# A change to a kernel

A Trainium2 kernel in raw Bass. Each change is traced through the code before it is run; then its result is given, and at the end why.

## The inputs

From the reference program:

~~~python
D_MODEL = 1024
BATCH = 1
SEQ = 256
DEPTH = 2
GRID_W = 64
D_GROUP = 256
N_GROUPS = 4
D_MIX = N_GROUPS * D_GROUP
HEAD_DIM = 64
CONV_A_WIDTH = 31
CONV_B_WIDTH = 3
SWA_Q_HEADS = D_GROUP // HEAD_DIM
SWA_KV_HEADS = 2
SWA_WINDOW = 128
SWA_BLOCK = 128
NA_HEADS = D_GROUP // HEAD_DIM
NA_KH_MAX = 8
NA_KW = 16
ROPE_THETA = 10000.0
EPS = 1e-6
NEG_INF = -1e30
SPLIT_SIZES = (
    D_GROUP, D_GROUP, D_GROUP,
    D_GROUP, D_GROUP, D_GROUP, D_GROUP,
    SWA_Q_HEADS * HEAD_DIM, SWA_KV_HEADS * HEAD_DIM,
    SWA_KV_HEADS * HEAD_DIM, D_GROUP,
    NA_HEADS * HEAD_DIM, NA_HEADS * HEAD_DIM,
    NA_HEADS * HEAD_DIM, D_GROUP,
)
D_IN = sum(SPLIT_SIZES)
D_MIX_2 = D_MODEL
FOX_WIDTH = D_MIX_2 // 4
DIL_WIDTH = D_MIX_2 // 4
HGRN_WIDTH = D_MIX_2 // 2
FOX_HEADS = FOX_WIDTH // HEAD_DIM
DIL_HEADS = DIL_WIDTH // HEAD_DIM
HGRN_EXPAND = 128
HGRN_HEADS = HGRN_WIDTH // HGRN_EXPAND
HGRN_VDIM = HGRN_WIDTH // HGRN_HEADS
HGRN_FDIM = HGRN_HEADS * HGRN_EXPAND
def setup_inputs(seed=0):
    out = dict(first_inputs(seed))
    for name, value in second_inputs(seed + 1).items():
        if name != "x":
            out[name + "_2"] = value
    return out
def setup_inputs(seed=0):
    import zlib
    import numpy as np
    out = dict(_drawn_inputs(seed))
    spreads = {}
    factors = {'conv_a_b': 4.641,
     'ln_a_g': 3.039,
     'ln_a_b': 8.0,
     'swa_sink': 8.0,
     'na_rpb': 5.955,
     'ffn1_norm_2': 4.644,
     'mix_norm_2': 4.104,
     'hgrn_lower_bounds_2': 31.968,
     'hgrn_out_norm_2': 22.678,
     'ffn2_norm_2': 5.581,
     'final_norm_2': 8.283}
    for name, (base, spread) in spreads.items():
        noise = np.random.default_rng([zlib.crc32(name.encode()), seed]).standard_normal(out[name].shape)
        drawn = base * np.exp(spread * noise) if base else spread * noise
        out[name] = jnp.asarray(drawn.astype(out[name].dtype))
    for name, factor in factors.items():
        out[name] = (out[name] * factor).astype(out[name].dtype)
    return out
~~~

## The kernel

This version passes the check below. Parts that the changes do not touch are left out, as marked.

~~~python
from contextlib import ExitStack
import numpy as np
import concourse.bass as bass
from concourse import mybir
F32 = mybir.dt.float32
F32R = mybir.dt.float32r
I32 = mybir.dt.int32
U8 = mybir.dt.uint8
ACT = mybir.ActivationFunctionType
ALU = mybir.AluOpType
X = mybir.AxisListType.X
P = 128
D = 1024
S = 256
KT = D // P
NT = S // P
DEPTH = 2
G = 256
HD = 64
NH = 4
TAPS_A = 31
TAPS_B = 3
PAD_A = TAPS_A // 2
GRID_W = 64
GRID_ROWS = S // GRID_W
RPB_ROWS = 15
RPB_COLS = 31
NA_KW = 16
F = 2816
FT = F // P
RING = 3
EPS = 1e-6
NEG = -1e30
SCALE = HD ** -0.5
LB_FLOOR = 1e-30
LN_SPLIT = 2.0 ** -60
LN_HALF = float(np.log(0.5))
COLS_1 = {n: i * G for i, n in enumerate(
    ["a_u", "a_v", "a_z", "b_b", "b_c", "b_x", "b_z", "c_q", "c_kv", "c_z", "d_q", "d_k", "d_v", "d_z"])}
ORDER_1 = ["a_u", "a_v", "c_q", "c_kv", "d_q", "d_k", "d_v", "c_z", "d_z", "b_c", "b_x", "b_b", "b_z", "a_z"]
WOUT_1 = [2, 3, 1, 0]
FF_COL = 3 * G
COLS_2 = {"fq": 0, "fk": G, "fv": 2 * G, "dq": 3 * G + 4, "dk": 4 * G + 4, "dv": 5 * G + 4}
for _i, _n in enumerate(["hq0", "hq1", "hf0", "hf1", "hi0", "hi1", "hg0", "hg1"]):
    COLS_2[_n] = 6 * G + 4 + _i * G
ORDER_2 = ["hf0", "hf1", "hq0", "hq1", "fq", "fk", "dq", "dk", "fv", "dv", "hi0", "hi1", "hg0", "hg1"]
WOUT_2 = [0, 1, 2, 3]
NPROJ = 14
NWOUT = 4
LAYER_1 = NPROJ + NWOUT
FFN = FT + FT // 2
LAYER_2 = 2 * FFN + NPROJ + NWOUT
BASE_2 = DEPTH * LAYER_1
SLOTS = BASE_2 + DEPTH * LAYER_2
FFN_TURNS = (FT // 2 - 1) // 2
DVE_TAPS_AT = {2: 3, 3: 3, 4: 2, 5: 2, 6: 3, 8: 2, 9: 2, 10: 2, 11: 1}
DVE_TAPS = sum(DVE_TAPS_AT.values())
PROD_RING = 5
CHUNKS = [4, 4, 4, 5, 5, 5, 5, 5, 4]
POOL_TAPS = [(1, j) for j in range(TAPS_A)] + [(0, j) for j in range(DVE_TAPS, TAPS_A)]
TAP_PRODS = len(POOL_TAPS) - 1
PRODS = TAP_PRODS + 4
assert sum(CHUNKS) == TAP_PRODS
GATES_1 = 5
GATES_2 = 4
SC_1, SC_2 = 7, 7
LV_2 = 5
HORDER = [0, 2, 1, 3]
AUX_1 = 9
AUX_ORDER_2 = (["gate", "diag0", "diag1"]
               + [f"{kind}{i}" for i in range(6, 13) for kind in ("level", "turn", "out")
                  if kind == "level" or (kind == "turn" and i in (7, 8)) or (kind == "out" and i >= 9)]
               + ["flip", "cross", "ho0", "ho1", "hn0", "hn1"])
AUX_2 = len(AUX_ORDER_2)
AUX_IX_2 = {n: i for i, n in enumerate(AUX_ORDER_2)}
NORMS = DEPTH + 3 * DEPTH
GAINS = NORMS + 2
PROJ_2 = 2 * FT + NPROJ
PJ_OF = [l * NPROJ for l in range(DEPTH)]
for _l in range(DEPTH):
    PJ_OF += [DEPTH * NPROJ + _l * PROJ_2 + _q for _q in (0, FT, FT + NPROJ)]
LAST_ORDER = [0, 2, 1, 3]
A_CW, A_CB, A_LG, A_LB, A_BW, A_ROWS = 0, 62, 64, 66, 68, 74
B_HN, B_LB, B_ROWS = 0, 4, 8
B_A, B_L1M, B_C1, B_KS, B_ALL = 8, 12, 16, 20, 24
C_ID, C_ROT1, C_SWAP, C_ROT2, C_COS, C_SIN, C_SWA, C_FOX, C_DIL, C_FREQ, C_FXB, NCONST = (
    0, 128, 256, 384, 512, 768, 1024, 1536, 2048, 2560, 2562, 2574)
FXR = 16
FX_TMP, FX_HI, FX_SIGN, FX_ONE, FX_SCALE, FX_BIAS = 0, 1, 2, 3, 4, 8
LEVELS = 7
DIAGONAL, UPPER, MASKS = LEVELS, LEVELS + 1, LEVELS + 2
LEVEL_AT = [2 * KT, 2 * KT - 1, 2 * KT - 2, 2 * KT - 3, 2 * KT - 4, 2 * KT - 5, 2 * KT - 6]
FLIP_AT, CROSS_AT = 3, 10
def constants():
    c = np.zeros((P, NCONST + P), np.float32)
    c[np.arange(P), NCONST + P - 1 - np.arange(P)] = 1.0
    c[:, C_ID:C_ID + P] = np.eye(P)
    for i in range(P):
        d = i % HD
        if d < HD // 2:
            c[i + HD // 2, C_ROT1 + i] = -1.0
        else:
            c[i - HD // 2, C_ROT1 + i] = 1.0
        c[(i + HD) % P, C_SWAP + i] = 1.0
        if d < 8:
            c[i + 8, C_ROT2 + i] = -1.0
        elif d < 16:
            c[i - 8, C_ROT2 + i] = 1.0
    inv = (np.float32(10000.0) ** (-np.arange(0, HD, 2, dtype=np.float32) / np.float32(HD))).astype(np.float32)
    ang = (np.arange(S, dtype=np.float32)[None, :] * inv[np.arange(P) % (HD // 2)][:, None]).astype(np.float32)
    c[:, C_COS:C_COS + S] = np.cos(ang)
    c[:, C_SIN:C_SIN + S] = np.sin(ang)
    f2 = (np.float32(500000.0) ** (-np.arange(0, 16, 2, dtype=np.float32) / np.float32(16))).astype(np.float32)
    d = np.arange(P) % HD
    c[:, C_FREQ] = np.where(d < 16, f2[d % 8], 0.0)
    q = np.arange(S)[:, None]
    k = np.arange(S)[None, :]
    swa = np.where(np.abs(k - q) <= 128, 0.0, NEG)
    causal = np.where(k <= q, 0.0, NEG)
    rel = q - k
    times = ((rel >= 0) & (rel <= 128)).astype(int) + ((rel >= 0) & (rel % 4 == 0)) + ((rel >= 0) & (rel % 16 == 0))
    dil = np.where(times > 0, np.log(np.maximum(times, 1)), NEG)
    for at, m in ((C_SWA, swa), (C_FOX, causal), (C_DIL, dil)):
        c[:, at:at + NT * S] = m.reshape(NT, P, S).transpose(1, 0, 2).reshape(P, NT * S)
    for part in range(4):
        for h in range(NH):
            r = c[part * NH + h]
            r[C_FXB + FX_TMP] = 8.0 if part % 2 else 0.0
            r[C_FXB + FX_HI] = -1.0 if part % 2 else 1.0
            r[C_FXB + FX_SIGN] = -1.0 if part < 2 else 0.0
            r[C_FXB + FX_ONE] = 0.0 if part < 2 else 1.0
            r[C_FXB + FX_SCALE + h] = 0.0 if part < 2 else 1.0
            r[C_FXB + FX_BIAS + h] = 1.0 if part < 2 else 0.0
    m = np.zeros((P, MASKS, P), np.uint8)
    s = np.arange(P)[:, None]
    t = np.arange(P)[None, :]
    for lv in range(LEVELS):
        h = 1 << lv
        m[:, lv] = (s // (2 * h) == t // (2 * h)) & (s // h % 2 != t // h % 2)
    m[:, DIAGONAL] = s == t
    m[:, UPPER] = s < t
    return c, m
def stacks_kernel(nc, a, out):
    with ExitStack() as ctx:
        def sb(name, shape, dt=F32):
            return ctx.enter_context(nc.sbuf_tensor(name, shape, dt))
        def psum(name, shape):
            return ctx.enter_context(nc.psum_tensor(name, shape, F32))
        def sem(name):
            return ctx.enter_context(nc.semaphore(name))
        w_raw = sb("w_raw", [P, RING, 2048])
        w_hi = sb("w_hi", [P, RING, 2048], F32R)
        w_lo = sb("w_lo", [P, RING, 2048], F32R)
        x = sb("x", [P, NT, D])
        h_both = sb("h_both", [P, KT, 2, S], F32R)
        h_hi, h_lo = h_both[:, :, 0, :], h_both[:, :, 1, :]
        y_hi = sb("y_hi", [P, KT, S], F32R)
        y_lo = sb("y_lo", [P, KT, S], F32R)
        proj = sb("proj", [P, NPROJ, 2 * S])
        probs = sb("probs", [P, 2, NH * S])
        xn = probs[:].rearrange("p t d -> p (t d)").rearrange("p (t d) -> p t d", t=NT)
        pT = sb("pT", [P, 2 * NH * P])
        inv_rows = sb("inv_rows", [P, 2, 2 * P])
        tmp = sb("tmp", [P, 2 * S])
        y_f = sb("y_f", [P, 2 * S])
        tanh = sb("tanh", [P, 2 * S])
        kc = sb("kc", [P, 2, S])
        work = sb("work", [P, 4, D])
        at_in = sb("at_in", [P, 2, NH, P])
        at_x = sb("at_x", [P, NH, P])
        cst = sb("cst", [P, NCONST])
        masks = sb("masks", [P, MASKS, P], U8)
        cos2 = sb("cos2", [P, S])
        sin2 = sb("sin2", [P, S])
        gain = pT
        rows = sb("rows", [P, 4, P])
        gT = sb("gT", [P, GAINS * KT])
        row_scale = sb("row_scale", [P, S])
        parA_all = sb("parA_all", [P, DEPTH, A_ROWS])
        parB_all = sb("parB_all", [P, DEPTH, B_ALL])
        sink_all = sb("sink_all", [P, DEPTH * NH])
        sink_of = sb("sink_of", [P, DEPTH, NH])
        foxb_all = sb("foxb_all", [FXR, DEPTH])
        wff_all = sb("wff_all", [P, DEPTH, KT * NH])
        wff_hi, wff_lo = y_lo[:, 5, 0:KT * FXR], y_lo[:, 6, 0:KT * FXR]
        small = sb("small", [P, 64])
        ss, ms, rstd, rstd_2 = small[:, 0:2], small[:, 2:4], small[:, 4:6], small[:, 6:8]
        neg_max, row_sum, row_inv = small[:, 8:16], small[:, 16:24], small[:, 24:32]
        sink_e = small[:, 32:36]
        ss_2, ms_2 = small[:, 60:62], small[:, 62:64]
        hss, hms, hrs = small[:, 36:44], small[:, 44:52], small[:, 52:60]
        minus_half = sb("minus_half", [P, 8])
        fz = sb("fz", [P, PROD_RING, S])
        fox_l, fox_r = y_hi[0:FXR, 4:8, :], y_lo[0:FXR, 4, :]
        ffz, ffs = kc[0:FXR, 0, :], kc[0:FXR, 1, :]
        ffm = at_x[0:FXR, 0:2, :].rearrange("p a b -> p (a b)")
        bound = probs[:, 0, :]
        fxb = cst[0:FXR, C_FXB:C_FXB + 12]
        bn_raw = sb("bn_raw", [P, NT, 6])
        bn = sb("bn", [P, NT, 2])
        ln_rstd = sb("ln_rstd", [P, NT])
        wk = work[:].rearrange("p a b -> p (a b)")
        na_bias = wk[:, 0:2048].rearrange("p (t h k) -> p t h k", t=NT, h=NH)
        WA = S + 2 * PAD_A
        conv_in = wk[:, 2048:2048 + 2 * WA].rearrange("p (c w) -> p c w", c=2)
        o1 = 2048 + 2 * WA
        conv_acc = wk[:, o1:o1 + 2 * S].rearrange("p (c w) -> p c w", c=2)
        o2 = o1 + 2 * S
        WB = S + 2
        cb_in = wk[:, o2:o2 + 2 * WB].rearrange("p (c w) -> p c w", c=2)
        x_gain = wk[:, 2048:4096].rearrange("p (t d) -> p t d", t=NT)
        tmp_act = [wk[:, q * 2 * S:(q + 1) * 2 * S] for q in range(2)]
        tmp_cross = [wk[:, 1024 + q * 2 * S:1024 + (q + 1) * 2 * S] for q in range(2)]
        fwd, rev, xq, ex = work[:, 0, :], work[:, 1, :], work[:, 2, :], work[:, 3, :]
        ident = cst[:, C_ID:C_ID + P]
        rot1 = cst[:, C_ROT1:C_ROT1 + P]
        swap = cst[:, C_SWAP:C_SWAP + P]
        rot2 = cst[:, C_ROT2:C_ROT2 + P]
        padded = y_f[0:DEPTH * NH * RPB_ROWS, 0:2 * P].rearrange("n (a c) -> n a c", a=2)
        flip = rows[:, 3, :]
        pos_i = rows[:, 0:2, :].rearrange("p a b -> p (a b)").bitcast(I32)
        ROWS, TABLES, CONSTS = 16 * 2, 16 * 2, 16 * 6
        wide = psum("wide", [P, 4, 512])
        pj, mix, aux = wide[:, 0:2, :], wide[:, 2, :], wide[:, 3, :]
        big = psum("big", [P, 4, 512])
        scratch = nc.dram_tensor("rpb_rows", (DEPTH * NH * RPB_ROWS, 2, P), F32)
        shifted = nc.dram_tensor("rpb_shifted", (DEPTH * NH * RPB_ROWS, GRID_W, GRID_W), F32).ap()
        raw_in = [sem(f"raw_in{r}") for r in range(RING)]
        hi_ready = sem("hi_ready")
        lo_ready = sem("lo_ready")
        slot_done = sem("slot_done")
        pj_read = [sem("pj_read_even"), sem("pj_read_odd")]
        x_in = [sem("x_in_left"), sem("x_in_right")]
        ident_in, gain_rows_in = sem("ident_in"), sem("gain_rows_in")
        rows_in, table_in, const_in = sem("rows_in"), sem("table_in"), sem("const_in")
        w_half = [sem(f"w_half_{i}{half}") for i in range(2) for half in "ab"]
        first_hi, first_lo = sem("first_hi"), sem("first_lo")
        gains_T, sink_ready = sem("gains_T"), sem("sink_ready")
        rpb_a, rpb_b, rpb_s = sem("rpb_a"), sem("rpb_b"), sem("rpb_s")
        gain_in = sem("gain_in")
        bias_in = sem("bias_in")
        par_T = sem("par_T")
        par_ready = sem("par_ready")
        dve_chain = sem("dve_chain")
        act_chain = sem("act_chain")
        pool_chain = sem("pool_chain")
        setup_act, setup_dve = sem("setup_act"), sem("setup_dve")
        angles_ready, sines_ready = sem("angles_ready"), sem("sines_ready")
        x_block = sem("x_block")
        x_gained = sem("x_gained")
        gT_ready = sem("gT_ready")
        rb_written, rb_ready = sem("rb_written"), sem("rb_ready")
        cross_ready, scaled_ready = sem("cross_ready"), sem("scaled_ready")
        silu_ready = sem("silu_ready")
        ss_ready = sem("ss_ready")
        rstd_ready = sem("rstd_ready")
        xT_ready = sem("xT_ready")
        hhi_ready = sem("hhi_ready")
        h_ready = sem("h_ready")
        acc_done = sem("acc_done")
        sc_written, sc_read = sem("sc_written"), sem("sc_read")
        probs_max, probs_exp = sem("probs_max"), sem("probs_exp")
        pt_written, pt_read = sem("pt_written"), sem("pt_read")
        mix_written, mix_read = sem("mix_written"), sem("mix_read")
        aux_written, aux_read = sem("aux_written"), sem("aux_read")
        yc_ready, yd_ready, yb_ready, ya_ready = sem("yc_ready"), sem("yd_ready"), sem("yb_ready"), sem("ya_ready")
        tanh_ready = sem("tanh_ready")
        gate_done = sem("gate_done")
# ... lines 269 to 294 left out
        def causal_keys(u):
            return P if u % 2 == 0 else S
        def gain_row(n):
            return n if n < DEPTH else n + 1
        def rms_count(n):
            return n if n < DEPTH else n + 1
        def gain_of(n, kt):
            at = gain_row(n) * KT + kt
            return gT[:, at:at + 1]
        def x_turned(kt):
            return big[:, kt // 2, (kt % 2) * S:(kt % 2 + 1) * S]
        def evacuated(q):
            return pj_read[q % 2], q // 2 + 1
        def rows_of(w, l):
            return w.rearrange("l (k p) c -> p l k c", p=P)[:, l]
# ... lines 310 to 312 left out
            def load(base, i, first, second):
                r = i % RING
                sp.wait_ge(lo_ready, base + i + 1)
                sp.sem_inc(sp_step, 1)
                for dst, src in (first, second):
                    sp.dma_start(dst, src).then_inc(raw_in[r], 16)
# ... lines 319 to 328 left out
            def relative_bias(l, s_):
                for r in range(GRID_ROWS):
                    src = shifted.rearrange("n c k -> c n k")[
                        :, bass.ds(l * (NH * RPB_ROWS) + (HORDER[s_] * RPB_ROWS + 7 - r), GRID_ROWS), :]
                    dst = na_bias[(r % 2) * GRID_W:(r % 2 + 1) * GRID_W, r // 2, s_, :]
                    sp.dma_start(dst.rearrange("p (a b) -> p a b", b=GRID_W), src).then_inc(bias_in, 16)
# ... lines 335 to 350 left out
                def gate_up(b, i, col):
                    dst = w_raw[:, i % RING, :].rearrange("p (k c) -> p k c", k=KT)
                    load(b, i, (dst[:, :, 0:P], rows_of(wg, l)[:, :, bass.ds(col, P)]),
                         (dst[:, :, P:G], rows_of(wu, l)[:, :, bass.ds(col, P)]))
                def down(b, i, tile):
                    dst = w_raw[:, i % RING, :].rearrange("p (k c) -> p k c", k=2)
                    src = wd.rearrange("l (k p) c -> p l k c", p=P)[:, l]
                    load(b, i, (dst[:, 0:1], src[:, bass.ds(tile, 1)]), (dst[:, 1:2], src[:, bass.ds(tile + 1, 1)]))
# ... lines 359 to 384 left out
        def _(act):
            links = [0]
            def link(ins):
                links[0] += 1
                ins.then_inc(act_chain, 1)
                act.wait_ge(act_chain, links[0])
            def relink():
                act.sem_clear(act_chain)
                links[0] = 0
            def round_hi(base, base3, i):
                r = i % RING
                act.wait_ge(raw_in[r], (base3 + i // RING) * 32 + 32)
                act.wait_ge(slot_done, base + i + 1)
                nc.scalar.activation(w_hi[:, r, :], w_raw[:, r, :], ACT.Copy).then_inc(hi_ready, 1)
            def square(t):
                nc.scalar.activation(xn[:, t, :], x[:, t, :], ACT.Square,
                                     accum_out=ss[:, t:t + 1]).then_inc(ss_ready, 1)
            def square_gained(t):
                act.wait_ge(ss_ready, (DEPTH + 1) * 2)
                act.wait_ge(x_gained, t + 1)
                nc.scalar.activation(xn[:, t, :], x_gain[:, t, :], ACT.Square,
                                     accum_out=ss_2[:, t:t + 1]).then_inc(ss_ready, 1)
            def normed_x(t):
                act.wait_ge(rstd_ready, DEPTH * 2 + t + 1)
                nc.scalar.activation(x[:, t, :], x_gain[:, t, :], ACT.Copy, scale=rstd[:, t:t + 1])
# ... lines 410 to 422 left out
            def spread_rows(n):
                act.wait_ge(rb_written, n + 1)
                nc.scalar.activation(row_scale[:], big[:, 0, 0:S], ACT.Copy).then_inc(rb_ready, 1)
            def copy_out(base, i, p, q):
                act.wait_ge(slot_done, base + i + 4)
                for t in range(NT):
                    ins = nc.scalar.activation(proj[:, p, t * S:(t + 1) * S], pj[:, p % 2, t * S:(t + 1) * S], ACT.Copy,
                                               scale=rstd[:, t:t + 1])
                ins.then_inc(evacuated(q)[0], 1)
            def gate_tanh(p, g):
                act.wait_ge(gate_done, g + 1)
                nc.scalar.activation(tanh[:], proj[:, p, :], ACT.Tanh, scale=0.5).then_inc(tanh_ready, 1)
# ... lines 435 to 444 left out
            def tap_products(l, k0, k1):
                act.wait_ge(conv_src, l + 1)
                for k in range(k0, k1):
                    c, j = POOL_TAPS[k + 1]
                    into_ring(l * PRODS + k, conv_in[:, c, j:j + S], parA_all[:, l, A_CW + 2 * j + c:A_CW + 2 * j + c + 1])
            def into_ring(n, src, w):
                if n >= PROD_RING:
                    act.wait_ge(prod_used, n - PROD_RING + 1)
                nc.scalar.activation(fz[:, n % PROD_RING, :], src, ACT.Copy, scale=w).then_inc(prod_full, 1)
            def inverse_copy(u, written):
                act.wait_ge(aux_written, written)
                nc.scalar.activation(inv_rows[:, u % 2, :], aux[:, 0:2 * P], ACT.Copy).then_inc(aux_read, 1)
            def second_key(l):
                act.wait_ge(aux_written, l * AUX_1 + 3)
                nc.scalar.activation(kc[:, 1, :], aux[:, 0:S], ACT.Copy).then_inc(aux_read, 1)
# ... lines 460 to 473 left out
            def load_gain(k):
                act.dma_start(gain[:], a["gains"][k].partition_broadcast(P)).then_inc(gain_in, 16)
            def load_tables():
                act.dma_start(cst[:, C_SWA:NCONST], a["consts"][:, C_SWA:NCONST]).then_inc(const_in, 16)
# ... lines 478 to 483 left out
            def half_hi(i, half):
                c = slice(half * 1024, (half + 1) * 1024)
                act.wait_ge(w_half[2 * i + half], 16)
                nc.scalar.activation(w_hi[:, i, c], w_raw[:, i, c], ACT.Copy).then_inc(hi_ready if half else first_hi, 1)
# ... lines 488 to 510 left out
            def bounds_exp():
                act.wait_ge(setup_dve, 1)
                nc.scalar.activation(hss.rearrange("p (l c) -> p l c", l=2), parB_all[:, :, B_LB:B_LB + 4],
                                     ACT.Exp).then_inc(setup_act, 1)
# ... lines 515 to 566 left out
                def cross_copy(b, i, parity):
                    act.wait_ge(slot_done, b + i + 4)
                    nc.scalar.activation(tmp_cross[parity].rearrange("p (c s) -> p c s", s=S),
                                         wide[:, 2 * parity:2 * parity + 2, S:2 * S], ACT.Copy).then_inc(cross_ready, 1)
                def gate_silu(fb_, g, parity):
                    act.wait_ge(scaled_ready, fb_ + g + 1)
                    gate = tmp_act[parity][:, 0:S]
                    nc.scalar.activation(gate, gate, ACT.Silu).then_inc(silu_ready, 1)
# ... lines 575 to 592 left out
            for l in range(DEPTH):
# ... lines 594 to 608 left out
                def magnitude(q):
                    act.wait_ge(*evacuated(mq + q))
                    link(nc.scalar.activation(xq[:, q * 2 * S:(q + 1) * 2 * S], proj[:, q, :], ACT.Abs))
# ... lines 612 to 634 left out
                def query_tanh():
                    act.wait_ge(gate_done, l * GATES_2 + DEPTH * GATES_1 + 1)
                    for q, buf in ((2, tanh), (3, y_f)):
                        act.wait_ge(*evacuated(mq + q))
                        nc.scalar.activation(buf[:], proj[:, q, :], ACT.Tanh, scale=0.5).then_inc(tanh_ready, 1)
                def bound_log():
                    nc.scalar.activation(bound, bound, ACT.Ln, bias=1.0).then_inc(soft_ready, 1)
                def fox_hi():
                    act.wait_ge(ffc_ready, l + 1)
                    nc.scalar.activation(fox_r, ffz, ACT.Copy, scale=1.0 / SCALE).then_inc(fxhi_ready, 1)
# ... lines 645 to 669 left out
                for i, name in enumerate(ORDER_2):
# ... lines 671 to 700 left out
                    if SC_2 + 1 <= i < SC_2 + 5:
                        pt_copy(un, i - SC_2 - 1, l * 4 + 8 + i - SC_2 - 1, causal_keys(i - SC_2 - 1))
                    if LV_2 <= i <= LV_2 - 1 + LEVELS:
                        level_exp(i - LV_2 + 1)
                    if SC_2 <= i < SC_2 + 4:
# ... lines 706 to 722 left out
        def _(dve):
            links = [0]
            def link(ins):
                links[0] += 1
                ins.then_inc(dve_chain, 1)
                dve.wait_ge(dve_chain, links[0])
            def relink():
                dve.sem_clear(dve_chain)
                links[0] = 0
            v = nc.vector
            def split_lo(base, i):
                r = i % RING
                dve.wait_ge(hi_ready, base + i + 1)
                v.tensor_tensor(w_lo[:, r, :], w_raw[:, r, :], w_hi[:, r, :].bitcast(F32),
                                ALU.subtract).then_inc(lo_ready, 1)
# ... lines 738 to 756 left out
            def add_to_x(section, b, sem_, count, factor):
                dve.wait_ge(sem_, count)
                xs = x[:, b % 2, (b // 2) * 512:(b // 2 + 1) * 512]
                v.scalar_tensor_tensor(out=xs, in0=big[:, b, :], scalar=factor, in1=xs,
                                       op0=ALU.mult, op1=ALU.add).then_inc(x_block, 1)
            def gained(t):
                v.tensor_tensor(x_gain[:, t, :], x[:, t, :], gain[:], ALU.mult).then_inc(x_gained, 1)
# ... lines 764 to 780 left out
            def copy_out(base, i, name, q):
                dve.wait_ge(slot_done, base + i + 4)
                if name == "c_kv":
                    v.tensor_tensor(proj[:, i, 0:S], pj[:, i % 2, 0:S], row_scale[:], ALU.mult)
                    for t in range(NT):
                        c = slice(S + t * P, S + (t + 1) * P)
                        ins = v.tensor_scalar(proj[:, i, c], pj[:, i % 2, c], rstd[:, t:t + 1], None, ALU.mult)
                else:
                    view = "p (c s) -> p c s"
                    ins = v.tensor_tensor(proj[:, i, :].rearrange(view, s=S), pj[:, i % 2, :].rearrange(view, s=S),
                                          row_scale[:].unsqueeze(1).to_broadcast([P, 2, S]), ALU.mult)
                ins.then_inc(evacuated(q)[0], 1)
# ... lines 793 to 845 left out
            def half_lo(i, half):
                c = slice(half * 1024, (half + 1) * 1024)
                dve.wait_ge(hi_ready if half else first_hi, i + 1)
                v.tensor_tensor(w_lo[:, i, c], w_raw[:, i, c], w_hi[:, i, c].bitcast(F32),
                                ALU.subtract).then_inc(lo_ready if half else first_lo, 1)
# ... lines 851 to 866 left out
            def bounds_shift():
                link(v.tensor_tensor(t0, raw[0], raw[1], ALU.max))
                v.tensor_tensor(raw[0], raw[0], t0, ALU.subtract)
                v.tensor_tensor(raw[1], raw[1], t0, ALU.subtract).then_inc(setup_dve, 1)
# ... lines 871 to 898 left out
            for l in range(DEPTH):
                base, un, ax = l * LAYER_1, l * 4, [0]
                AX = lambda: l * AUX_1 + ax[0]
                def step_aux():
                    n = AX()
                    ax[0] += 1
                    return n
# ... lines 906 to 1021 left out
                link(v.scalar_tensor_tensor(out=y_f[:], in0=ca, scalar=0.25, in1=proj[:, ix["a_z"], :],
                                            op0=ALU.mult, op1=ALU.mult))
                split_y(y_f[:].rearrange(two, s=S), 0, slice(0, S), ya_ready, l + 1)
                assert ax[0] == AUX_1
                split_lo(base, NPROJ + 1 + RING)
                section_end(l, base, LAYER_1, 1.0, 1)
            def ffn(n, base, pb, last, between=None):
                def evacuate(pb_, g, turn, parity):
                    view = "p (c s) -> p c s"
                    both = tmp_act[parity].rearrange(view, s=S)
                    dve.wait_ge(cross_ready, pb_ + g + 1)
                    v.tensor_tensor(both, wide[:, 2 * parity:2 * parity + 2, 0:S],
                                    tmp_cross[parity].rearrange(view, s=S), ALU.add).then_inc(pj_read[parity], 1)
                    dve.wait_ge(pj_read[parity], PJ_OF[n] // 2 + turn + g // 2 + 1)
                    v.tensor_tensor(both, both, row_scale[:].unsqueeze(1).to_broadcast([P, 2, S]), ALU.mult
                                    ).then_inc(scaled_ready, 1)
                def activation(pb_, g, parity):
                    dve.wait_ge(silu_ready, pb_ + g + 1)
                    yv = y_f[:, parity * S:(parity + 1) * S]
                    link(v.tensor_tensor(yv, tmp_act[parity][:, 0:S], tmp_act[parity][:, S:2 * S], ALU.mult))
                    hi, lo = y_hi[:, g % 4, :], y_lo[:, g % 4, :]
                    link(v.tensor_copy(hi, yv))
                    v.tensor_tensor(lo, yv, hi.bitcast(F32), ALU.subtract).then_inc(prod_ready, 1)
                dve.wait_ge(rb_ready, n + 1)
                for i in range(2):
                    evacuate(pb, i, 0, i)
                    split_lo(base, i + RING)
                    activation(pb, i, i)
                if between:
                    between()
                def turn(j, slots, product_first=()):
                    for i in range(2, 8):
                        s = (i - 2) // 3
                        gg = (i - 2) % 3
                        g = 2 + 2 * s + gg
                        if gg < 2:
                            evacuate(pb + 4 * j, g, 2 * j, g % 2)
                        if i in product_first:
                            activation(pb + 4 * j, g, g % 2)
                        if i in slots:
                            split_lo(base + 6 * j, i + RING)
                        if gg < 2 and i not in product_first:
                            activation(pb + 4 * j, g, g % 2)
                with dve.Fori(0, FFN_TURNS - 1) as j:
                    relink()
                    turn(j, range(2, 8))
                relink()
                turn(FFN_TURNS - 1, range(2, 7), (6,))
                if not last:
                    section_end(n, base, FFN, 0.5, 1)
            for l in range(DEPTH):
                base = l * LAYER_2 + BASE_2
                pj2, fb = l * PROJ_2 + DEPTH * NPROJ, l * (2 * FT)
                mq = pj2 + FT
                ffn(l * 3 + DEPTH, base, fb, False, None if l else bounds_clip)
                mb, un, ax2 = base + FFN, l * 4 + 2 * 4, l * AUX_2 + DEPTH * AUX_1
                parB = parB_all[:, l, :]
                four = lambda w: w.rearrange("p (k g h) -> p k g h", g=4, h=NH)
                wff = wff_all[:, l, :].rearrange("p (k h) -> p k h", h=NH).unsqueeze(2).to_broadcast([P, KT, 4, NH])
                link(v.tensor_copy(four(wff_hi), wff))
                v.tensor_tensor(four(wff_lo), wff, four(wff_hi.bitcast(F32)), ALU.subtract).then_inc(par_ready, 1)
                ix = {n: i for i, n in enumerate(ORDER_2)}
                def aux_in(what):
                    dve.wait_ge(aux_written, ax2 + AUX_IX_2[what] + 1)
                    dve.sem_inc(dve_step, 1)
                def aux_freed(what):
                    dve.wait_ge(aux_read, ax2 + AUX_IX_2[what] + 2)
                def plain_y(i, kt):
                    u = i - SC_2 - 2
                    aux_freed(f"out{i}")
                    cols = slice((u % 2) * P, (u % 2 + 1) * P)
                    two = "p (c s) -> p c s"
                    yv = y_f[:, 0:2 * P].rearrange(two, s=P)
                    dve.wait_ge(mix_written, un + u + 2)
                    v.tensor_tensor(yv, mix[:, 0:2 * P].rearrange(two, s=P), inv_rows[:, u % 2, :].rearrange(two, s=P),
                                    ALU.mult).then_inc(mix_read, 1)
                    dve.wait_ge(mix_read, un + u + 2)
                    split_y(yv, kt, cols, yc_ready if u < 2 else yd_ready, l * 2 + 2 * DEPTH + u % 2 + 1)
                keys_of, queries_of = xq[:, 0:NH * P], xq[:, NH * P:2 * NH * P]
                def factors(lv):
                    hn = 1 << lv
                    dve.wait_ge(exp_ready, l * 8 + lv + 1)
                    if lv == LEVELS:
                        tile = lambda b, t: b.rearrange("p (h t s) -> p h t s", t=NT, s=P)[:, :, t]
                        packed = lambda b: b.rearrange("p (h s) -> p h s", s=P)
                        v.tensor_tensor(packed(keys_of), tile(kk, 0), tile(ex, 0), ALU.mult)
                        v.tensor_tensor(packed(queries_of), tile(qq, 1), tile(ex, 1), ALU.mult).then_inc(xq_ready, 1)
                        return
                    side = lambda b, t, s_: b.rearrange("p (h t n s x) -> p h t n s x", t=NT, s=2, x=hn,
                                                        n=P // (2 * hn))[:, :, t, :, s_]
                    def packed(b, t, s_):
                        heads = b.rearrange("p (h q) -> p h q", q=P)
                        return (heads[:, :, ::-1] if t else heads).rearrange("p h (n s x) -> p h n s x", s=2, x=hn)[:, :, :, s_]
                    for t in range(NT):
                        v.tensor_tensor(packed(keys_of, t, 0), side(kk, t, 0), side(ex, t, 0), ALU.mult)
                        ins = v.tensor_tensor(packed(queries_of, t, 1), side(qq, t, 1), side(ex, t, 1), ALU.mult)
                    ins.then_inc(xq_ready, 1)
                spread_mask = lambda m: masks[:, m, :].unsqueeze(1).to_broadcast([P, NH, P])
                by_head = aux.rearrange("p (h t) -> p h t", h=NH)
                def take_diagonal(what, tile):
                    aux_in(what)
                    v.copy_predicated(at_in[:, tile], spread_mask(DIAGONAL), by_head).then_inc(aux_read, 1)
                def take_level(what, lv):
                    aux_in(what)
                    v.copy_predicated(at_x[:], spread_mask(lv), by_head).then_inc(aux_read, 1)
                def take_sums():
                    v.copy_predicated(at_in[:, 0], spread_mask(UPPER), at_x[:])
                    aux_in("flip")
                    v.copy_predicated(at_in[:, 1], spread_mask(UPPER), by_head[:, :, ::-1]).then_inc(aux_read, 1)
                    aux_in("cross")
                    v.tensor_copy(at_x[:].rearrange("p h t -> p (h t)"), aux).then_inc(aux_read, 1)
                def head(b, h):
                    return b[:, h * S:(h + 1) * S]
                kk = proj[:, 0:2, :].rearrange("p a b -> p (a b)")
                qq = proj[:, 2:4, :].rearrange("p a b -> p (a b)")
                g0 = l * GATES_2 + DEPTH * GATES_1
                def output_gate(g, i):
                    dve.wait_ge(tanh_ready, g0 + g + 1)
                    for h in range(2):
                        nw = B_HN + 2 * (g - 2) + h
                        ins = v.tensor_scalar(proj[:, i, h * S:(h + 1) * S], tanh[:, h * S:(h + 1) * S], 1.0,
                                              parB[:, nw:nw + 1], ALU.add, ALU.mult)
                    ins.then_inc(gate_done, 1)
                def first_four():
                    copy_out(mb, 0, "hf0", mq)
                    if l == 0:
                        bounds_logs()
                    split_lo(mb, RING)
                    copy_out(mb, 1, "hf1", mq + 1)
                    aux_in("gate")
                    v.tensor_tensor(ffz, aux[0:FXR, 0:S], row_scale[0:FXR, :], ALU.mult).then_inc(aux_read, 1)
                    aux_freed("gate")
                    dve.sem_inc(ff_ready, 1)
                    copy_out(mb, 2, "hq0", mq + 2)
                    dve.wait_ge(soft_ready, l * 2 + 1)
                    v.scalar_tensor_tensor(out=fwd, in0=kk, scalar=0.0, in1=xq, op0=ALU.min,
                                           op1=ALU.subtract).then_inc(soft_used, 1)
                    split_lo(mb, 1 + RING)
                    v.scalar_tensor_tensor(out=ex, in0=kk, scalar=0.0, in1=xq, op0=ALU.max,
                                           op1=ALU.add).then_inc(soft_used, 1)
                    dve.wait_ge(fflog_ready, l + 1)
                    v.tensor_tensor_scan(ffz, ffs, ffm, 0.0, ALU.mult, ALU.add).then_inc(ffc_ready, 1)
                    dve.wait_ge(fwd_read, l + 1)
                    for h in range(NH):
                        ins = v.tensor_scalar(head(fwd, h), head(fwd, h), parB[:, B_L1M + h:B_L1M + h + 1],
                                              parB[:, B_A + h:B_A + h + 1], ALU.add, ALU.max)
                    link(ins)
                    split_lo(mb, 2 + RING)
                    copy_out(mb, 3, "hq1", mq + 3)
                    for g, (q, buf) in enumerate(((2, tanh), (3, y_f))):
                        dve.wait_ge(tanh_ready, g0 + g + 1)
                        v.scalar_tensor_tensor(out=proj[:, q, :], in0=buf[:], scalar=1.0, in1=proj[:, q, :],
                                               op0=ALU.add, op1=ALU.mult).then_inc(gate_done, 1)
                    copy_out(mb, 4, "fq", mq + 4)
                    dve.wait_ge(soft_ready, l * 2 + 2)
                    link(v.tensor_tensor(fwd, fwd, bound, ALU.add))
                    dve.wait_ge(rev_ready, l + 1)
                    dve.sem_inc(fr_ready, 1)
                def first_level():
                    take_diagonal("diag0", 0)
                    split_lo(mb, 3 + RING)
                    dve.wait_ge(fxhi_ready, l + 1)
                    dve.wait_ge(ffm_ready, l + 1)
                    v.scalar_tensor_tensor(out=fox_r, in0=fox_r.bitcast(F32), scalar=fxb[:, FX_HI:FX_HI + 1], in1=ffm,
                                           op0=ALU.mult, op1=ALU.add).then_inc(fxv_ready, 1)
                    copy_out(mb, 5, "fk", mq + 5)
                    take_diagonal("diag1", 1)
                    dve.wait_ge(gate_done, g0 + 3)
                    factors(0)
                    split_lo(mb, 4 + RING)
                dve.wait_ge(rb_ready, l * 3 + 3 + 1)
                first_four()
                first_level()
                for i, name in list(enumerate(ORDER_2))[LV_2 + 1:]:
                    pl = i - LV_2 - 1
                    split_lo(mb, i - 1 + RING)
                    if pl < LEVELS:
                        take_level(f"level{i}", pl)
                        factors(pl + 1)
                    else:
                        take_sums()
                    if name not in ("fv", "dv", "hi0", "hi1"):
                        copy_out(mb, i, name, mq + i)
                    u = i - SC_2
                    if 0 <= u - 1 < 4:
                        finish(un, u - 1, False)
                    if 0 <= u < 4:
                        at = (C_FOX if u < 2 else C_DIL) + (u % 2) * S
                        n = causal_keys(u)
                        soft(un, u, cst[:, at:at + n].unsqueeze(1).to_broadcast([P, NH, n]), None, n)
                    if i in (7, 8):
                        dve.wait_ge(sines_ready, l + 1)
                        q = proj[:, ix["dq" if i == 7 else "dk"], :]
                        rotate(ax2 + AUX_IX_2[f"turn{i}"], q, cos2[:], sin2[:], 2, q)
                    if 0 <= u - 2 < 4:
                        plain_y(i, 0 if u - 2 < 2 else 2)
                    if name == "hg0":
                        output_gate(2, i)
                def head_sums(t):
                    dve.wait_ge(ho_copied, l * NT + t + 1)
                    v.tensor_reduce(hss[:, 4 * t:4 * t + 4], rev[:, t * 2 * S:(t + 1) * 2 * S].rearrange("p (h e) -> p h e", h=NH),
                                    X, ALU.add).then_inc(ho_ready, 1)
                def head_norm(t):
                    dve.wait_ge(hms_ready, DEPTH + l * NT + t + 1)
                    o = fwd[:, t * 2 * S:(t + 1) * 2 * S].rearrange("p (h e) -> p h e", h=NH)
                    v.tensor_tensor(o, o, hrs[:, 4 * t:4 * t + 4].unsqueeze(2).to_broadcast([P, NH, P]),
                                    ALU.mult).then_inc(hon_ready, 1)
                def head_gate(t):
                    aux_in(f"hn{t}")
                    cols = slice(t * P, (t + 1) * P)
                    gate = proj[:, ix["hg0"]:ix["hg0"] + 2, :].rearrange("p a (b s) -> p (a b) s", s=S)[:, :, cols]
                    yv = y_f[:].rearrange("p (h s) -> p h s", s=P)
                    v.tensor_tensor(yv, aux.rearrange("p (h s) -> p h s", s=P), gate, ALU.mult).then_inc(aux_read, 1)
                    aux_freed(f"hn{t}")
                    hi, lo = y_hi[:, 4:8, cols], y_lo[:, 4:8, cols]
                    link(v.tensor_copy(hi, yv))
                    v.tensor_tensor(lo, yv, hi.bitcast(F32), ALU.subtract).then_inc(yh_ready, 1)
                    dve.wait_ge(yh_ready, l * NT + t + 1)
                head_sums(0)
                output_gate(3, NPROJ - 1)
                head_norm(0)
                split_lo(mb, NPROJ - 1 + RING)
                head_sums(1)
                head_norm(1)
                head_gate(0)
                head_gate(1)
                split_lo(mb, NPROJ + RING)
                split_lo(mb, NPROJ + 1 + RING)
                section_end(l * 3 + DEPTH + 1, mb, LAYER_1, 1.0, 1)
                ffn(l * 3 + DEPTH + 2, mb + LAYER_1, fb + FT, l == DEPTH - 1)
            for pos, b in enumerate(LAST_ORDER):
                sem_, count = (acc_done, (NORMS - 1) * 3 + pos + 1) if pos < 3 else (slot_done, SLOTS + 3)
                add_to_x(NORMS - 1, b, sem_, count, 0.5)
            dve.wait_ge(gain_in, 32)
            for t in range(NT):
                scaled(GAINS - 1, t).then_inc(out_ready, 1)
        @block.gpsimd
        def _(pool):
            g = nc.gpsimd
            links = [0]
            def link(ins):
                links[0] += 1
                ins.then_inc(pool_chain, 1)
                pool.wait_ge(pool_chain, links[0])
            def relink():
                pool.sem_clear(pool_chain)
                links[0] = 0
            def inverse_root(out_, sums, scratch_, count, n, ready):
                link(g.tensor_scalar(scratch_, sums, 1.0 / count, EPS, ALU.mult, ALU.add))
                g.tensor_tensor(out_, scratch_, minus_half[:, 0:n], ALU.pow).then_inc(ready, 1)
            def norm(k):
                for t in range(NT):
                    c = slice(t, t + 1)
                    pool.wait_ge(ss_ready, k * 2 + t + 1)
                    pool.sem_inc(pool_step, 1)
                    inverse_root(rstd[:, c], ss[:, c], ms[:, c], D, 1, rstd_ready)
            link(g.memset(minus_half[:], -0.5))
            link(g.tensor_scalar(ms, minus_half[:, 0:NT], -2.0, 0.0, ALU.mult, ALU.add))
            link(g.tensor_tensor(rstd, ms, minus_half[:, 0:NT], ALU.pow))
            half = NA_KW // 2
            table = a["na_rpb"].rearrange("l h r c -> (l h r) c")
            link(g.memset(padded, NEG))
            pool.dma_start(padded[:, 0, 63 - half:63 + half], table[:, RPB_COLS // 2 - half:RPB_COLS // 2 + half]).then_inc(rpb_a, 16)
            pool.dma_start(padded[:, 1, 48:48 + RPB_COLS], table).then_inc(rpb_a, 16)
            pool.wait_ge(rpb_a, 32)
            pool.dma_start(scratch.ap(), padded).then_inc(rpb_b, 16)
            pool.wait_ge(rpb_b, 16)
            def spread_table(l):
                right, last = GRID_W - half + 1, GRID_W - NA_KW
                n, at = NH * RPB_ROWS, l * NH * RPB_ROWS * 2 * P
                band = lambda first, step, rows_, cols: bass.AP(scratch, at + first, [[2 * P, n], [step, rows_], [1, cols]])
                dst = shifted[l * n:(l + 1) * n]
                for to, src in (
                        (dst[:, half:right, :], band(63 - half, -1, right - half, GRID_W)),
                        (dst[:, 0:half, 0:NA_KW], band(P + 63, -1, half, NA_KW)),
                        (dst[:, 0:half, NA_KW:], band(0, 0, half, last)),
                        (dst[:, right:, last:], band(P + 63 - right + last, -1, half - 1, NA_KW)),
                        (dst[:, right:, 0:last], band(0, 0, half - 1, last))):
                    pool.dma_start(to, src).then_inc(rpb_s, 16)
            norm(0)
            spread_table(0)
            g.memset(at_in[:], 0.0)
            link(g.memset(at_x[:], 0.0))
            for l in range(DEPTH):
                def add_product(n, acc):
                    pool.wait_ge(prod_full, n + 1)
                    g.tensor_tensor(acc, acc, fz[:, n % PROD_RING, :], ALU.add).then_inc(prod_used, 1)
                    pool.wait_ge(prod_used, n + 1)
                part = inv_rows[:, 0, :]
                link(g.memset(part, 0.0))
                pool.wait_ge(conv_src, l + 1)
                pool.sem_inc(pool_step, 1)
                for k, (c, j) in enumerate(POOL_TAPS):
                    if k == 0:
                        link(g.tensor_scalar(conv_acc[:, c], conv_in[:, c, j:j + S], parA_all[:, l, A_CW + 2 * j + c:A_CW + 2 * j + c + 1],
                                             parA_all[:, l, A_CB + c:A_CB + c + 1], ALU.mult, ALU.add))
                        continue
                    add_product(l * PRODS + k - 1, conv_acc[:, c] if c else part)
                pool.wait_ge(conv_part, l + 1)
                pool.sem_inc(pool_step, 1)
                g.tensor_tensor(conv_acc[:, 0], conv_acc[:, 0], part, ALU.add).then_inc(conv_ready, 1)
                if l < DEPTH - 1:
                    spread_table(l + 1)
                two = "p (c s) -> p c s"
                b_c, b_x, b_b = (proj[:, ORDER_1.index(n), :] for n in ("b_c", "b_x", "b_b"))
                cbx = b_c.rearrange(two, s=S)
                for n in ("b_c", "b_x"):
                    pool.wait_ge(*evacuated(l * NPROJ + ORDER_1.index(n)))
                pool.sem_inc(pool_step, 1)
                g.tensor_tensor(cb_in[:, :, 1:1 + S], cbx, b_x.rearrange(two, s=S), ALU.mult).then_inc(short_in, 1)
                for c in range(2):
                    pool.wait_ge(short_first, l * 2 + c + 1)
                    for j in range(1, TAPS_B):
                        add_product(l * PRODS + TAP_PRODS + 2 * c + j - 1, cbx[:, c])
                pool.wait_ge(*evacuated(l * NPROJ + ORDER_1.index("b_b")))
                pool.sem_inc(pool_step, 1)
                g.tensor_tensor(b_c, b_c, b_b, ALU.mult).then_inc(short_conv, 1)
                pool.wait_ge(ho_ready, l + 1)
                pool.sem_inc(pool_step, 1)
                inverse_root(ln_rstd[:], ln_rstd[:], ms, 1.0, NT, hms_ready)
                norm(l + 1)
            link(g.tensor_scalar(ms_2, ms, EPS, None, ALU.mult))
            for t in range(NT):
                c = slice(t, t + 1)
                pool.wait_ge(ss_ready, (DEPTH + 1) * 2 + t + 1)
                pool.sem_inc(pool_step, 1)
                link(g.tensor_scalar(ms_2[:, c], ss_2[:, c], 1.0 / D, ms_2[:, c], ALU.mult, ALU.add))
                g.tensor_tensor(rstd_2[:, c], ms_2[:, c], minus_half[:, 0:1], ALU.pow).then_inc(rstd_ready, 1)
            for l in range(DEPTH):
                if l:
                    norm(l * 3 + 3)
                turns = at_x[:, 0:2, :].rearrange("p a b -> p (a b)")
                angle, part_of = kc[:, 0, :], kc[:, 1, :]
                link(g.tensor_copy(angle, pos_i))
                link(g.tensor_scalar(angle, angle, cst[:, C_FREQ:C_FREQ + 1], None, ALU.mult))
                for dst, quarter in ((sin2[:], 0.0), (cos2[:], 0.25)):
                    link(g.tensor_scalar(turns, angle, 1.0 / (2 * np.pi), quarter, ALU.mult, ALU.add))
                    link(g.tensor_scalar(turns, turns, 12582912.0, None, ALU.add))
                    link(g.tensor_scalar(turns, turns, -12582912.0, None, ALU.add))
                    link(g.tensor_copy(dst, angle))
                    for part in (-6.28125, -0.0019350051879882812, -3.0199159819e-07):
                        link(g.tensor_scalar(part_of, turns, part, None, ALU.mult))
                        link(g.tensor_tensor(dst, dst, part_of, ALU.add))
                    link(g.tensor_scalar(dst, dst, 2 * np.pi * quarter, None, ALU.add))
                    link(g.tensor_scalar(dst, dst, 3.1415925, -3.1415925, ALU.min, ALU.max))
                pool.sem_inc(angles_ready, 1)
                norm(l * 3 + 4)
                g.memset(rev, 0.0).then_inc(rev_ready, 1)
                pool.wait_ge(ff_ready, l + 1)
                link(g.tensor_scalar(ffm, ffz, foxb_all[:, l:l + 1], 0.0, ALU.add, ALU.min))
                pool.wait_ge(ffl_ready, l + 1)
                link(g.tensor_tensor(ffm, ffm, ffs, ALU.subtract))
                g.memset(ffs, 1.0).then_inc(fflog_ready, 1)
                pool.wait_ge(ffc_ready, l + 1)
                pool.sem_inc(pool_step, 1)
                g.tensor_scalar(ffm, ffz, fxb[:, FX_TMP:FX_TMP + 1], None, ALU.mult).then_inc(ffm_ready, 1)
                for lv in range(LEVELS):
                    hn = 1 << lv
                    f = fwd.rearrange("p (n s h) -> p n s h", s=2, h=hn)
# ... lines 1381 to 1394 left out
        def _(pe):
            t_ = nc.tensor
            def product(o, a_hi, a_lo, b_hi, b_lo, first, last):
                t_.matmul(o, a_hi, b_hi, start=first, stop=False, skip_group_check=True)
                t_.matmul(o, a_hi, b_lo, start=False, stop=False, skip_group_check=True)
                return t_.matmul(o, a_lo, b_hi, start=False, stop=last, skip_group_check=True)
            def slot(i, k):
                r = i % RING
                return (w_hi[:, r, :].rearrange("p (k c) -> p k c", k=k),
                        w_lo[:, r, :].rearrange("p (k c) -> p k c", k=k))
# ... lines 1405 to 1464 left out
            def turn_parameters():
                pe.wait_ge(rows_in, ROWS)
                for r, n in enumerate((A_ROWS, A_ROWS, DEPTH * B_ROWS)):
                    ins = t_.transpose(mix[:, r * P:r * P + n], rows[0:n, r, :], ident[0:n, 0:n])
                ins.then_inc(par_T, 1)
# ... lines 1470 to 1514 left out
                def out_of(s_):
                    return big[:, s_ // 2, (s_ % 2) * S:(s_ % 2) * S + keys]
# ... lines 1517 to 1563 left out
                def aux_free():
                    pe.wait_ge(aux_read, l * AUX_1 + n_aux[0] + 1)
                    n_aux[0] += 1
# ... lines 1567 to 1569 left out
                    def second_key():
                        aux_free()
                        pe.wait_ge(qk_ready, l * 2 + 2)
                        t_.matmul(aux[:, 0:S], swap, kc[:, 0, :], start=True, stop=True).then_inc(aux_written, 1)
# ... lines 1574 to 1592 left out
                        def half(b, h):
                            return b[(h % 2) * HD:(h % 2 + 1) * HD]
# ... lines 1595 to 1633 left out
                def free(g, turn):
                    return pj_read[g % 2], q // 2 + g // 2 + turn
                def down(b, i, pbj, d, first, last):
                    pe.wait_ge(prod_ready, pbj + 2 * d + 4)
                    pe.wait_ge(lo_ready, b + i + 4)
                    tm_sum(b, i, first, last, (2 * d) % 4)
# ... lines 1640 to 1660 left out
            for l in range(DEPTH):
# ... lines 1662 to 1668 left out
                def aux_free(what):
                    assert AUX_IX_2[what] == n_aux2[0]
                    pe.wait_ge(aux_read, ax0 + n_aux2[0] + 1)
                    n_aux2[0] += 1
# ... lines 1673 to 1684 left out
                for i, name in enumerate(ORDER_2):
                    pl = i - LV_2 - 1
                    def first_diagonal():
                        pe.wait_ge(kk_ready, l + 1)
                        pe.wait_ge(gate_done, l * GATES_2 + DEPTH * GATES_1 + 3)
                        level_tile("diag0", kk, qq, 0, 0)
                    def level():
                        pe.wait_ge(xq_ready, l * 8 + pl + 2)
                        packed_tile(f"level{i}")
                    def turn_second():
                        aux_free("flip")
                        pe.wait_ge(const_in, CONSTS)
                        t_.matmul(aux, flip, at_x[:].rearrange("p h t -> p (h t)"), start=True, stop=True).then_inc(aux_written, 1)
                    def cross():
                        pe.wait_ge(xq_ready, l * 8 + LEVELS + 2)
                        packed_tile("cross")
                    if pl == -1:
                        between = {KT: first_diagonal}
                    elif 0 <= pl < LEVELS:
                        between = {LEVEL_AT[pl]: level}
                    else:
                        between = {FLIP_AT: turn_second, CROSS_AT: cross} if pl == LEVELS else {}
                    if i >= 2:
                        project(mb, i, evacuated(mq + i - 2), i % 2, "TM" if name in ("fv", "dv", "hi0", "hi1") else "FM", between)
                    if pl == -1:
                        level_tile("diag1", kk, qq, 1, 1)
                    if 2 * KT in between:
# ... lines 1712 to 1725 left out
                    def half(name_, h):
                        return proj[(h % 2) * HD:(h % 2 + 1) * HD, ix[name_], (h // 2) * S:(h // 2 + 1) * S]
# ... lines 1728 to 1782 left out
_INS = ["x", "w_in", "w_out", "swa_sink", "na_rpb", "positions_2", "ffn1_w_gate_2", "ffn1_w_up_2", "ffn1_w_down_2",
        "w_in_2", "fox_forget_bias_2", "w_out_2", "ffn2_w_gate_2", "ffn2_w_up_2", "ffn2_w_down_2"]
def kernel(**inputs):
# ... lines 1786 to 1790 left out
    given["fox_forget_bias_2"] = np.ascontiguousarray(np.tile(np.asarray(inputs["fox_forget_bias_2"]), (1, 4)).T)
# ... lines 1792 to 1804 left out
    for name, arr in given.items():
        arrays[f"in_{name}"] = arr
        handles[name] = nc.dram_tensor(f"in_{name}", arr.shape, mybir.dt.from_np(arr.dtype), kind="ExternalInput").ap()
    out = nc.dram_tensor("out", (1, S, D), F32, kind="ExternalOutput").ap()
# ... lines 1809 to 1812 left out
~~~

## The check

Each version is built for the chip and then run in the instruction-level simulator with its race detector on. The run must end, and the outputs must be finite and agree with the reference within bounds. A version can fail by a data race, a semaphore race, a deadlock, NaN or inf, wrong values, a read of memory that it has not written, or a refusal by the build. The simulator fills memory that was never written with NaN and refuses most reads of bytes that still belong to an earlier tile.

## Change 1, to the kernel above

~~~diff
--- before.py
+++ after.py
@@ -90,7 +90,7 @@
 LEVELS = 7
 DIAGONAL, UPPER, MASKS = LEVELS, LEVELS + 1, LEVELS + 2
 LEVEL_AT = [2 * KT, 2 * KT - 1, 2 * KT - 2, 2 * KT - 3, 2 * KT - 4, 2 * KT - 5, 2 * KT - 6]
-FLIP_AT, CROSS_AT = 3, 10
+FLIP_AT, CROSS_AT = 5, 10
 def constants():
     c = np.zeros((P, NCONST + P), np.float32)
     c[np.arange(P), NCONST + P - 1 - np.arange(P)] = 1.0
@@ -1194,12 +1194,12 @@
                 first_level()
                 for i, name in list(enumerate(ORDER_2))[LV_2 + 1:]:
                     pl = i - LV_2 - 1
+                    if pl == LEVELS:
+                        take_sums()
                     split_lo(mb, i - 1 + RING)
                     if pl < LEVELS:
                         take_level(f"level{i}", pl)
                         factors(pl + 1)
-                    else:
-                        take_sums()
                     if name not in ("fv", "dv", "hi0", "hi1"):
                         copy_out(mb, i, name, mq + i)
                     u = i - SC_2
~~~

### Trace

1. Hunk 1 moves `FLIP_AT` from 3 to 5; `CROSS_AT` stays 10. Both are keys of `between` for the PE's `project` at `pl == LEVELS`. The tiles concerned are "flip" and "cross", in `aux` (bank 3 of `wide`). Hunk 2, on the Vector queue, places `take_sums()` ahead of `split_lo(mb, i - 1 + RING)` and drops the `else`. It touches `at_in`, `at_x`, `aux`, `aux_written`, `aux_read`, `dve_step`, and `w_raw`/`w_hi`/`w_lo` with `hi_ready`/`lo_ready`.

2. Does the new condition select the same trips? The loop covers i = 6..13, so pl = 0..7. The first trip (pl 0), a middle one (i=9, pl 3) and i=12 (pl 6) use `take_level` as before. Only i=13 has pl = 7 = LEVELS. The old `else` held for exactly that trip. `take_sums` still runs once per layer, and increment totals are unchanged.

3. What is reordered at i=13? Old: `split_lo(mb, 15)`, then sums; new: sums, then `split_lo(mb, 15)`. "hg1" is copied out, but both old and new positions precede that `copy_out(mb, 13, ...)`. With u = 6, `finish`, `soft` and `plain_y` do not run.

4. The first operation of `take_sums` has no wait: `v.copy_predicated(at_in[:, 0], spread_mask(UPPER), at_x[:])`. Did the displaced `hi_ready` wait protect its `at_x` input? `take_level("level12", 6)` writes `at_x` and increments `aux_read`. Later in trip 12, `plain_y` has u=3 and calls `aux_freed("out12")`, which waits for `ax2 + AUX_IX_2["out12"] + 2`. "level12" precedes "out12" in `AUX_ORDER_2`, and that count includes its increment. The Vector write is therefore complete; a completion wait stands between them.

5. Is `at_in[:, 0]` ready? `take_diagonal("diag0", 0)` increments the same `aux_read`, so step 4's count covers it too. Its next write, `at_in[:, 1]`, follows `aux_in("flip")`, and "diag1" is covered likewise.

6. Can PE and Vector now wait on each other? Vector reaches `aux_in("flip")` without finishing slot 15. The PE emits flip and cross inside `project(mb, 13, ...)`. The printed `down` pattern gives slot i readiness as `lo_ready` b+i+4, hence mb+17 for slot 13. Trip 11 issues `split_lo(mb, 13)`, and trip 12 issues slot 14. Slot 15 is a w_out slot, beyond `NPROJ` = 14. The bank wait is `evacuated(mq + 11)`; "hi1" is excluded from Vector's copies, so Activation supplies it. No printed requirement points at slot 15. The body of `project` is left out.

7. Flip needs the read of "out12", already awaited by Vector in trip 12. Cross needs `xq_ready` l*8+9: `factors(0)` through `factors(7)` supply eight, and the level waits (`pl + 2` at pl 0 means two after `factors(1)`... ) need checking. Level pl consumes `factors(pl)`, so pl=0 asks l*8+2; the wait constants sit one above the number needed, implying an initial unit. Cross at LEVELS+2 = 9 then means all eight factors, and `factors(7)` ran in trip 12. Both waits can be met.

8. Do loads or rounding stall? Load i waits `lo_ready` base+i+1, the completion of slot i-3. Loads 16 and 17 need slots 13 and 14, both before the sums. Load 18 needs slot 15, which follows cross. `round_hi` for 15 waits slot 12 through `slot_done` mb+16, with no dependency there on the moved sums or on slot 15's split. When slot 15 is split late, `hi_ready` still proves slot 12's reads finished, and `lo_ready` still guards raw buffer 0.

9. Does a later consumer rely on `aux_read` to prove slot 15 split? The printed weight consumer waits `lo_ready` itself. Later Vector work starts with `head_sums(0)`, guarded by `ho_copied`. Section-end waits are unseen, but `lo_ready` increments keep their order and values.

10. Does position 5 disturb an accumulation? Flip is `t_.matmul(aux, ...)` with `start=True`; by the Trainium skill's PSUM page this clears only bank 3's bits. The projection accumulates in a `pj` bank, 0 or 1. Flip still precedes cross, since 5 < 10, matching `AUX_ORDER_2`. Cross's rewrite of `at_x` waits for `aux_in("cross")`, after the earlier flip matmul in PE order, and matmuls complete in program order. Whether key 5 is visited is inside `project`; keys 3, 8 and 10..16 are already used, which suggests step indices.

11. No fault follows from the printed lines. The riskiest access is the unguarded first read of `at_x`, closed by `aux_freed(f"out{i}")` in trip 12. The forecast is a pass, with the hidden `project` loop as the residual risk.

Verdict before the run: it passes the check (chance of passing: 91 in 100).

### Result

The version passed the check. It also gave the right result on a Trainium2 chip.

## Why change 1 passed

A near version deadlocked:

~~~text
DeadlockException: Deadlock detected!
simulate(): machine quiescent with 50 timeline(s) still parked — deadlock:
  core 0 I-1651: parked on SemWait { wait: SyncWait { sync_type: semaphore, id: 159, ant_name: Some("aux_written"), wait_mode: sem_ge_imm, wait_value: Some(37), wait_reg: None }, receive_overhead_ns: 8 }
  core 0 I-3441: parked on SemWait { wait: SyncWait { sync_type: semaphore, id: 105, ant_name: Some("slot_done"), wait_mode: sem_ge_imm, wait_value: Some(86), wait_reg: None }, receive_overhead_ns: 7 }
[cut]
~~~

From that version to this one:

~~~diff
--- before.py
+++ after.py
@@ -1195,4 +1195,6 @@
                 for i, name in list(enumerate(ORDER_2))[LV_2 + 1:]:
                     pl = i - LV_2 - 1
+                    if pl == LEVELS:
+                        take_sums()
                     split_lo(mb, i - 1 + RING)
                     if pl < LEVELS:
~~~

The place most open to a break is trip i=13, where `take_sums()` now runs ahead of `split_lo(mb, 15)`. It must still run exactly once, and its first operation has no wait of its own. `if pl == LEVELS: take_sums()` selects only i=13. In trip 12 `aux_freed("out12")` waits for `aux_read` >= 18+15+2 = 35 in layer 0, which includes the increment of the last `take_level`, so `at_x` is settled.

The near version lacks that call; its `else` branch is gone too. Flip and cross are then never read. In layer 0 `aux_free("cross")` asks for 18+17+1 = 36, and `aux_read` stops at 35 (34 tile reads and an initial unit, inferred from the waits). The PE likely parks inside slot 13's projection. `aux_written >= 37` is 18+18+1, the tile "ho0", behind cross. `slot_done >= 86` is 69+13+4, slot 13's completion; `copy_out` of "hg1" waits for that value, and so does `round_hi` for slot 16. The message does not name which of them is parked.

The deciding rule comes from the code: each tile of `aux` waits for the read of the one before it. The version also gave the right result on a chip.

The trace in hindsight. The forecast was right. Step 2 decides the trip selection, step 4 the unguarded read, step 6 the possible cycle. One phrase is false: step 7 says "means two after `factors(1)`"; the wait of l*8+2 at pl=0 is met by the initial unit and `factors(0)`, as the same step then states. The other counts hold on recounting: `factors(0)` to `factors(7)` are eight, and load 18 needs slot 15's split at base+19. Steps 6 and 10 leaned on the left-out body of `project`, and Activation as supplier of "hi1" was inferred. The result settles that key 5 is visited and that nothing in slot 13 up to cross needs slot 15. The trace did not spell out that cross needs flip's read increment, which the near run exposes.

To carry over. When a call that frees a shared PSUM tile is moved between branches of an unrolled loop, check that it still runs on exactly one trip and that its increments meet the next tile's wait. Then find the earlier wait that covers its first, unguarded read.
